# A change to a kernel

A Trainium2 kernel in Tile. Each change is traced through the code before it is run; then its result is given, and at the end why.

## The inputs

From the reference program:

~~~python
D_MODEL = 1024
BATCH = 1
SEQ = 512
DEPTH = 1
HEAD_DIM = 64
BLK = 128
NEG_INF = -1e30
SWA_WINDOW = 128
A_Q_HEADS = 4
A_KV_HEADS = 2
A_GROUP = A_Q_HEADS // A_KV_HEADS
A_COLS = (A_Q_HEADS + 2 * A_KV_HEADS) * HEAD_DIM
DILATED_PAIRS = ((128, 1), (512, 4), (2048, 16))
B_N_GROUPS = len(DILATED_PAIRS)
B_HEADS_PER_GROUP = 4
B_HEADS = B_N_GROUPS * B_HEADS_PER_GROUP
B_COLS = 3 * B_HEADS * HEAD_DIM
SEQ_ALIGN = BLK * max(d for _, d in DILATED_PAIRS)
C_HEADS = 8
C_NOPE = 64
C_ROPE = 32
C_V = 64
Q_LORA = 256
KV_LORA = 128
ROPE_THETA = 10000.0
C_COLS = Q_LORA + KV_LORA + C_ROPE
N_IN = A_COLS + B_COLS + C_COLS
D_MIX = A_Q_HEADS * HEAD_DIM + B_HEADS_PER_GROUP * HEAD_DIM + C_HEADS * C_V
N_BUCKETS = 32
MAX_DISTANCE = 2048
N_BIAS_HEADS = A_Q_HEADS + B_HEADS
N_GROUPS = 4
EXPERTS_PER_GROUP = 8
N_EXPERTS = N_GROUPS * EXPERTS_PER_GROUP
TOP_K = 2
D_EXPERT = 256
ROW_BLK = 256
DEEPNORM_ALPHA = (2 * DEPTH) ** 0.25
DEEPNORM_BETA = (8 * DEPTH) ** -0.25
def setup_inputs(seed=0):
    out = dict(first_inputs(seed))
    for name, value in second_inputs(seed + 1).items():
        if name != "x":
            out[name + "_2"] = value
    return out
def setup_inputs(seed=0):
    import zlib
    import numpy as np
    out = dict(_drawn_inputs(seed))
    spreads = {}
    factors = {'sinks': 8.0,
     'rel_bias': 3.714,
     'mla_q_norm': 7.32,
     'mla_kv_norm': 3.995,
     'b_route_group': 4.434,
     'b_route_expert': 3.605,
     'norm_cross_2': 8.0,
     'norm_mem_2': 8.0,
     'norm_ffn_2': 2.768,
     'ev_attn_qk_gain_2': 8.0,
     'ev_mlstm_gain_2': 5.754,
     'od_na_qk_gain_2': 8.0,
     'od_na_rpb_2': 7.076,
     'od_diff_qk_gain_2': 7.369,
     'od_diff_lambda_2': 3.546,
     'od_diff_gain_2': 7.238,
     'ca_qk_gain_2': 8.0}
    for name, (base, spread) in spreads.items():
        noise = np.random.default_rng([zlib.crc32(name.encode()), seed]).standard_normal(out[name].shape)
        drawn = base * np.exp(spread * noise) if base else spread * noise
        out[name] = jnp.asarray(drawn.astype(out[name].dtype))
    for name, factor in factors.items():
        out[name] = (out[name] * factor).astype(out[name].dtype)
    return out
~~~

## The kernel

This version passes the check below. Parts that the changes do not touch are left out, as marked.

~~~python
import heapq
import itertools
import math
import numpy as np
import concourse.bass as bass
import concourse.tile as tile
from concourse import mybir
from concourse.bass import ds
F32 = mybir.dt.float32
F32R = mybir.dt.float32r
BF16 = mybir.dt.bfloat16
I32 = mybir.dt.int32
U32 = mybir.dt.uint32
AF = mybir.ActivationFunctionType
OP = mybir.AluOpType
AX = mybir.AxisListType
PSUM = bass.MemoryType.PSUM
DRAM = bass.MemoryType.DRAM
T, D, NT, KD = 512, 1024, 4, 8
NEG = -1e30
ALPHA = 2.0 ** 0.25
NE, CAP, DE = 32, 64, 256
SLOTS = NE * CAP
# ... lines 24 to 33 stand in the diff
    large = 16 + (np.log(d / np.float32(16)) / np.float32(math.log(2048 / 16)) * np.float32(16)).astype(np.int32)
    return np.where(dist < 16, dist, np.minimum(large, 31))
def _t5_bi(rel):
    n = np.abs(rel)
    d = np.maximum(n, 1).astype(np.float32)
    large = np.minimum(8 + (np.log(d / np.float32(8)) / np.float32(math.log(128 / 8)) * np.float32(8)).astype(np.int32), 15)
    return np.where(rel > 0, 16, 0) + np.where(n < 8, n, large)
def make_consts():
# ... lines 42 to 61 left out
    def oh(dist, ok, step, bucket=_t5_uni):
        o = np.zeros((128, len(dist)), f)
        b = bucket(np.maximum(dist, 0) * step)
        for i, (bb, k) in enumerate(zip(b, ok)):
# ... lines 66 to 122 left out
def layout(i):
# ... lines 124 to 152 left out
    gu = np.concatenate([i["w_expert_gate"][0], i["w_expert_up"][0]], 2).reshape(NE, 2, 4, 128, 512)
    a["w_gu"] = np.ascontiguousarray(gu.transpose(0, 1, 3, 2, 4)).reshape(NE, 2, 128, 2048)
    dn = i["w_expert_down"][0].reshape(NE, 2, 128, 1024)
# ... lines 156 to 179 left out
    for l in range(2):
# ... lines 181 to 186 left out
        cw = np.concatenate([i["ffn_conv_w_2"][l], i["ffn_conv_b_2"][l][None]], 0).reshape(4, 2, NPAIR, 128)
        a[f"cw{l}"] = np.ascontiguousarray(cw.transpose(3, 2, 1, 0)).reshape(128, -1)
        dn = i["ffn_w_down_2"][l].reshape(NPAIR, 128, 2, 512)
# ... lines 190 to 195 left out
    return bass.AP(tensor=ap.tensor, offset=ap.offset, ap=[[0, 128], [1, n]])
# ... lines 197 to 200 left out
def weave(*streams):
    live = [[0.0, g, r] for g, r in streams]
    while live:
        live.sort(key=lambda s: s[0])
        for i, s in enumerate(live):
            c = next(s[1], None)
            if c is WAIT:
                continue
            for w in live[:i]:
                w[0] = s[0]
            if c is None:
                live.remove(s)
            else:
                s[0] += c / s[2]
                yield c
            break
        else:
            yield WAIT
def pipe(units):
    units = iter(units)
    active, more = [], True
    while more or active:
# ... lines 223 to 229 left out
        for a in list(active):
# ... lines 231 to 234 left out
            if r is None:
# ... lines 236 to 242 left out
class Norm:
    def __init__(self, P, gain, n=NT, delay=6.0):
        self.P, self.gain, self.n, self.T_, self.delay = P, gain, n, None, delay
        self.todo = {}
    def start(self):
        if self.T_ is None:
            self.g = self.P.row(self.gain)
            self.T_ = self.P.new_T(8, self.n * 128)
    def part(self, t, x):
        P, nc = self.P, self.P.nc
        self.start()
        xn = P.u(D)
        ss = P.s(1)
        nc.scalar.activation(xn, x, AF.Square, accum_out=ss)
        y = P.ms_eps(ss, D, 1e-6)
        nc.vector.scalar_tensor_tensor(xn, x, y, self.g, op0=OP.mult, op1=OP.mult)
        self.todo[t] = xn
        P.later(self.delay, lambda: self.need(t))
    def need(self, t):
        if t in self.todo:
            self.P.trans(self.todo.pop(t), self.T_, 0, 8, slice(t * 128, (t + 1) * 128))
class Route:
    def __init__(self, P):
        self.P, self.xh = P, None
    def start(self):
        P, nc, d = self.P, self.P.nc, self.P.d
        if self.xh is not None:
            return
        self.xh, self.xl, self.done = [None] * NT, [None] * NT, set()
        self.wr = P.u(8, 36)
        nc.gpsimd.dma_start(self.wr, d["w_r"].rearrange("p (k c) -> p k c", c=36))
        misc = P.u(1024)
        place = [0]
        def ld(src, n):
            t = misc[:, place[0]:place[0] + n]
            place[0] += n
            nc.gpsimd.dma_start(t, src)
            return t
        cst = lambda n: ld(d["consts"][:, COFF[n][0]:COFF[n][0] + COFF[n][1]], COFF[n][1])
        self.br = ld(bc(d["b_r"], 36), 36)
        self.iota, self.iota32, self.thr, self.goff, uf = (cst(n) for n in ("iota256", "iota32", "thr7", "goff", "upper"))
        bfs = P.rp.tile([128, 2, 128], BF16, name="bfs")
# ... lines 285 to 287 left out
        self.lg = P.at()[:, :NT * 64].rearrange("p (t c) -> p t c", t=NT)
    def part(self, t, x):
        P = self.P
        self.start()
        self.xh[t], self.xl[t] = P.u(D, dt=F32R), P.u(D, dt=F32R)
        P.later(8.0, lambda: self.logits(t, x))
    def logits(self, t, x):
        P, nc = self.P, self.P.nc
        xT = P.u(8, 128)
        for b in range(0, 8, 4):
# ... lines 298 to 308 stand in the diff
    def __init__(self, tc, d):
# ... lines 310 to 316 stand in the diff
    def run(self, gen):
        stuck = 0
        for c in gen:
            stuck = stuck + 1 if c is WAIT else 0
            assert stuck < 1000, "streams wait for each other"
            self.now += 0.5 if c is WAIT else c
            while self.queue and self.queue[0][0] <= self.now:
                heapq.heappop(self.queue)[2]()
    def until(self, delay):
        t = self.now + delay
# ... lines 327 to 331 left out
    def u(self, *shape, dt=F32, p=128):
        n = int(np.prod(shape))
        t = self.up.tile([128, 1032], dt, name="u", bufs=NU)[:p, :n]
        if len(shape) == 2:
            t = t.rearrange("p (a b) -> p a b", b=shape[1])
        elif len(shape) == 3:
            t = t.rearrange("p (a b c) -> p a b c", b=shape[1], c=shape[2])
        elif len(shape) == 4:
            t = t.rearrange("p (a b c e) -> p a b c e", b=shape[1], c=shape[2], e=shape[3])
# ... lines 341 to 347 stand in the diff
    def s2(self):
        return self.hp.tile([128, 128], F32, name="s2", bufs=2)
    def mm(self):
        return self.ps.tile([128, 512], F32, name="mm", bufs=4)
    def at(self):
        return self.ps.tile([128, 512], F32, name="at", bufs=4)
# ... lines 354 to 358 left out
    def row(self, ap, n=D):
# ... lines 360 to 362 left out
    def copy(self, out, in_):
        self.flip ^= 1
        if self.flip:
            self.nc.scalar.activation(out, in_, AF.Copy)
        else:
            self.nc.vector.tensor_copy(out, in_)
    def split(self, h, l, src, scale=None):
        nc = self.nc
        if scale is None:
            nc.scalar.activation(h, src, AF.Copy)
            nc.vector.tensor_sub(l, src, h)
        else:
            nc.scalar.activation(h, src, AF.Copy, scale=scale)
            nc.vector.scalar_tensor_tensor(l, src, scale, h, op0=OP.mult, op1=OP.subtract)
    def wraw(self, ap):
        t = self.wp.tile([128, 1024], F32, name="wr", bufs=NR)
# ... lines 379 to 389 stand in the diff
        return [(h[:, j * cw:(j + 1) * cw], l[:, j * cw:(j + 1) * cw]) for j in range(m)]
    def load(self, aps, kt, cw):
        kc = min(kt, 1024 // cw)
        parts = []
        for ap in aps:
            for k in range(0, kt, kc):
                m = min(kc, kt - k)
                raw = self.wraw(ap[:, k * cw:(k + m) * cw] if len(ap.shape) == 2 else ap[:, k:k + m])
                parts += self.wsplit(raw, m, cw)
        return parts
    def mm3(self, out, sh, sl, mh, ml, first, last):
        mm = self.nc.tensor.matmul
        mm(out, sl, mh, start=first, stop=False)
        mm(out, sh, ml, start=False, stop=False)
        mm(out, sh, mh, start=False, stop=last)
    def rsqrt(self, v):
        nc = self.nc
        y, t = self.s(*v.shape[1:], p=v.shape[0]), self.s(*v.shape[1:], p=v.shape[0])
        nc.vector.tensor_scalar(y.bitcast(I32), v.bitcast(I32), -0.5, 1597463007.0, op0=OP.mult, op1=OP.add)
        one = len(v.shape) == 2 and v.shape[1] == 1
        for i in range(3):
            if one:
                nc.vector.scalar_tensor_tensor(t, y, v, y, op0=OP.mult, op1=OP.mult)
                nc.vector.scalar_tensor_tensor(y, t, (-3.0, -12.0, -768.0)[i], y, op0=OP.add, op1=OP.mult)
            else:
                nc.vector.scalar_tensor_tensor(t, y, -0.5, y, op0=OP.mult, op1=OP.mult)
                nc.vector.tensor_mul(t, t, v)
                nc.vector.scalar_tensor_tensor(y, t, 1.5, y, op0=OP.add, op1=OP.mult)
        if one:
            nc.vector.tensor_scalar(y, y, -1.0 / 8192, None, op0=OP.mult)
        return y
    def ms_eps(self, ss, n, eps):
        v = self.s(*ss.shape[1:])
        self.nc.vector.tensor_scalar(v, ss, 1.0 / n, eps, op0=OP.mult, op1=OP.add)
        return self.rsqrt(v)
    def new_T(self, kt=8, n=T):
        m = 1024 // n
        return tuple([self.u(m, n, dt=F32R) for _ in range(kt // m)] for _ in range(2))
    def trans(self, src, T_, k0, nb, sl):
        nc = self.nc
        for b0 in range(0, nb, 4):
# ... lines 431 to 434 left out
            m = T_[0][0].shape[1]
            for b in range(0, b1 - b0, m):
                i = (k0 + b0 + b) // m
                self.split(T_[0][i][:, :, sl], T_[1][i][:, :, sl], tp[:, b:b + m])
    def trans_k(self, srcs, T_, k, perm=None):
        tp = self.at()
        for t in range(NT):
            self.nc.tensor.transpose(tp[:, t * 128:(t + 1) * 128], srcs[t], self.ident)
        h, l = self.tk(T_, k)
        if perm:
            h, l, tp = perm(h), perm(l), tp.rearrange("p (j r c) -> p j r c", j=4, c=16)
        for t in range(NT) if perm else (0,):
            if perm:
                self.split(h[:, t], l[:, t], tp[:, t])
            else:
                self.split(h, l, tp)
    def tk(self, T_, k, sl=slice(None)):
        m = next(x for x in T_[0] if x is not None).shape[1]
        return T_[0][k // m][:, k % m, sl], T_[1][k // m][:, k % m, sl]
    def tm(self, T_, ws, cw, tiles, sink, tok=None, need=None):
        for t in tiles:
            if need:
                need(t)
            o = self.mm()
            for k, w in enumerate(ws):
                h, l = self.tk(T_, k)
                if tok:
                    h, l = tok(h, t), tok(l, t)
                else:
                    h, l = h[:, t * 128:(t + 1) * 128], l[:, t * 128:(t + 1) * 128]
                self.mm3(o[:, :cw], h, l, *w, k == 0, k == len(ws) - 1)
                if k % 2 and k < len(ws) - 1:
                    yield 2 * c3(cw)
            sink(t, o[:, :cw])
            yield 2 * c3(cw)
    def fm(self, T_, ws, m, sink, need=None):
        o = self.mm()
        sw = slice(m * 128, (m + 1) * 128)
        for n in range(2 if need else 1):
            sl = slice(n * 256, (n + 1) * 256) if need else slice(None)
            if need:
                need(2 * n)
                need(2 * n + 1)
            for k, (wh, wl) in enumerate(ws):
                self.mm3(o[:, sl], wh[:, sw], wl[:, sw], *self.tk(T_, k, sl), k == 0, k == len(ws) - 1)
                if k % 2 and k < len(ws) - 1:
                    yield 2 * c3(256 if need else T)
        sink(o)
        yield 2 * c3(256 if need else T)
    def jobs(self, js):
        w = js[0][0]()
        for i, (_, go) in enumerate(js):
# ... lines 487 to 493 stand in the diff
        ws = [self.load([w[n, c]], 4, 512) for n, c in todo[:1]]
        for i, (n, c) in enumerate(todo):
            if i + 1 < len(todo):
                ws.append(self.load([w[todo[i + 1][0], todo[i + 1][1]]], 4, 512))
            if c == order[0]:
                os = [self.mm() for _ in range(NT)]
            for t in range(NT):
                while ready and not ready(c, t):
                    yield WAIT
                for k in range(4):
                    self.mm3(os[t], *self.tk(T_, c * 4 + k, slice(t * 128, (t + 1) * 128)), *ws[i][k],
                             k == 0 and c == order[0], k == 3 and c == order[-1])
                if c == order[-1]:
                    x = X[t][:, n * 512:(n + 1) * 512]
                    if alpha is None:
# ... lines 509 to 522 stand in the diff
        nc.vector.tensor_scalar(m, mv[:, 0:1], -1.0, None, op0=OP.mult)
        nc.scalar.activation(x, x, AF.Identity, bias=m)
        nc.vector.tensor_scalar(v, mv[:, 1:2], 1e-5, None, op0=OP.add)
        y = self.rsqrt(v)
        nc.vector.scalar_tensor_tensor(x, x, y, g, op0=OP.mult, op1=OP.mult)
        eng.tensor_add(x, x, b)
    def attn(self, nh, N, score, v, dv, out, bias=None, sink=None, lse=None, fin=None):
        nc = self.nc
        nm, l = lse if lse is not None else (self.s(nh), self.s(nh))
        buf = self.u(1024)
        p, pt = (b.rearrange("p (a n) -> p a n", n=N) for b in (buf[:, 0:nh * N], buf[:, nh * N:2 * nh * N]))
        sv = self.at()[:, :nh * N].rearrange("p (a n) -> p a n", n=N)
        cost = sum(score(sv[:, i], i) for i in range(nh))
        if bias is not None:
# ... lines 537 to 541 left out
        if sink is not None:
            nc.vector.tensor_tensor(nm, nm, sink, op=OP.max)
        if bias is not None:
            nc.vector.tensor_scalar(nm, nm, -1.0, None, op0=OP.mult)
        for i in range(nh):
            nc.scalar.activation(p[:, i], sv[:, i] if bias is None else p[:, i], AF.Exp, bias=nm[:, i:i + 1],
                                 accum_out=l[:, i:i + 1])
        if sink is not None:
# ... lines 550 to 554 left out
        o = yield from self.pv(p, buf[:, nh * N:2 * nh * N], v, dv)
# ... lines 556 to 558 left out
        if fin:
            fin()
        yield 0.22 * nh * N / 128, 0
    def pv(self, p, pt, v, dv):
# ... lines 563 to 566 left out
        tp = self.at()[:, :len(blocks) * 128].rearrange("p (b n) -> p b n", n=128)
        for j, (i, b) in enumerate(blocks):
            nc.tensor.transpose(tp[:, j], p[:, i, b * 128:(b + 1) * 128], self.ident)
        self.copy(pt, tp)
        yield 0.11 * len(blocks), 0
        o = self.at()[:, :nh * dv].rearrange("p (h e) -> p h e", e=dv)
        for j, (i, b) in enumerate(blocks):
# ... lines 574 to 581 left out
    def q_stack(self, dst_e, dst_o, src, scale=None):
        nc = self.nc
        for d, a, b in ((dst_e, 0, 64), (dst_o, 64, 0)):
            if scale is None:
                nc.scalar.activation(d[a:a + 64], src[a:a + 64], AF.Copy)
                nc.vector.tensor_sub(d[b:b + 64], src[a:a + 64], d[a:a + 64])
            else:
                s = scale if isinstance(scale, float) else scale[a:a + 64]
                nc.scalar.activation(d[a:a + 64], src[a:a + 64], AF.Copy, scale=s)
                nc.vector.scalar_tensor_tensor(d[b:b + 64], src[a:a + 64], s, d[a:a + 64],
                                               op0=OP.mult, op1=OP.subtract)
    def k_stack(self, h_e, h_o, l_e, l_o, src, scale=None):
# ... lines 594 to 620 left out
        nc.gpsimd.dma_start(rep, bass.AP(tensor=a.tensor, offset=a.offset, ap=[[0, 128], [L, nh], [1, L]]))
        a = rep[:, :, :]
        return bass.AP(tensor=a.tensor, offset=a.offset + 127, ap=[[nh * L - 1, 128], [L, nh], [1, cols]])
# ... lines 624 to 635 left out
    def first_mixer(self, start, done, side):
        nc, d = self.nc, self.d
        hT = self.new_T()
        xs = [self.u(D) for _ in range(NT)]
# ... lines 640 to 656 left out
        mT = [None] * 4, [None] * 4
# ... lines 658 to 684 left out
        qkc, qs, ks_, ready = [], [], [], set()
# ... lines 686 to 745 left out
        def tms(name, cw, vs, tok=None):
# ... lines 747 to 761 left out
        def band(g, p, t, bias):
# ... lines 763 to 765 left out
            kv = lambda h: p if g == 0 else h
# ... lines 767 to 831 left out
        def together():
# ... lines 833 to 835 left out
            rows = [self.u(T, p=4) for _ in range(4)]
            mx = rows[3]
            for g in range(3):
# ... lines 839 to 841 left out
                self.copy(rows[g].rearrange("p (t i) -> p t i", t=4) if g == 0 else
# ... lines 843 to 853 left out
            for i, (a, perm) in enumerate(((rows[0], 0), (rows[1], 1), (rows[2], 1), (mx, 0), (mx, 1))):
# ... lines 855 to 866 left out
            for g in (0, 2, 1):
                for f in range(2):
# ... lines 869 to 872 left out
                    if g == 0:
                        nc.scalar.activation(a, tp.rearrange("p t i -> p (t i)"), AF.Copy)
# ... lines 875 to 879 left out
            for f in range(2):
                self.split(*self.tk(mT, 2 + f), acc[:, f])
                have.add(2 + f)
        X = [self.u(D) for _ in range(NT)]
        def output():
            start()
# ... lines 886 to 895 stand in the diff
            yield from side()
            yield from output()
        yield from weave((chain(), 1.0), (attention(), RATE_M1))
        return X
    def expert_rows(self):
        nc = self.nc
        self.yd = self.dp.tile([SLOTS + 64 * MAXOVER, D], F32, name="yd")
        z = self.u(D)
        nc.gpsimd.memset(z, 0.0)
# ... lines 905 to 917 stand in the diff
            if k == 3:
                yield 1.7, 0
        a = self.u(2, 512, p=64)
        gl, gs = a[:, 0], a[:, 1]
        nc.scalar.activation(gl, g[64:128], AF.Copy)
        nc.vector.tensor_add(gs, g[0:64], gl)
        sl, h = gl[:, 0:256], gl[:, 256:512]
        nc.scalar.activation(sl, gs[:, 0:256], AF.Silu)
        nc.vector.tensor_mul(h, sl, gs[:, 256:512])
        yield 1.7, 0
        wd = [dw() for _ in range(2)]
        for j in range(2):
            nc.sync.dma_start(wd[j], dn[:, j * 1024:(j + 1) * 1024])
        tp = self.at()[:, 0:128].rearrange("p (k s) -> p k s", s=64)
        for k in range(2):
            nc.tensor.transpose(tp[:, k], h[:, k * 128:(k + 1) * 128], self.ident[0:64, 0:64])
        hs = self.hp.tile([128, 2, 64], F32, name="hs", bufs=2)
        nc.scalar.activation(hs, tp, AF.Copy)
        yield 0.2, 0
        y = self.u(D, p=64)
        for n in range(2):
            o = self.mm()
            sn = slice(n * 512, (n + 1) * 512)
            for k in range(2):
                nc.tensor.matmul(o[0:64], hs[:, k], wd[k][:, sn], start=(k == 0), stop=(k == 1))
            if n:
                nc.vector.tensor_copy(y[:, sn], o[0:64])
            else:
                nc.scalar.activation(y[:, sn], o[0:64], AF.Copy)
        nc.gpsimd.dma_start(dst, y)
        yield 3.5, 0
    def gather(self, oh, xh, xl, n, xs):
        nc = self.nc
        for k in range(8):
            g = self.at()[:, :n * 128].rearrange("p (a m) -> p a m", a=2)
            for p, x in enumerate((xh, xl)):
                for t in range(NT):
                    nc.tensor.matmul(g[:, p], x[t][:, k * 128:(k + 1) * 128], oh(t), start=(t == 0), stop=(t == NT - 1))
            self.copy(xs[k // 2][:, k % 2].rearrange("p e a s -> p a e s"), g.rearrange("p a (e s) -> p a e s", s=64))
            yield 0.86
    def new_xs(self, n):
        return [self.u(2, n, 2, 64, dt=F32R) for _ in range(4)]
# ... lines 960 to 967 left out
    def route(self, r):
# ... lines 969 to 1012 left out
        nc.vector.tensor_tensor(prod, e1h, bcol(pre[:, 0:NT], 2, 2), op=OP.mult)
# ... lines 1014 to 1025 left out
        nc.vector.tensor_tensor(prod, e1h, oe.unsqueeze(1).unsqueeze(1).to_broadcast([128, NT, 2, 32]), op=OP.mult)
# ... lines 1027 to 1029 left out
        nc.vector.scalar_tensor_tensor(dm, f2(eid), 64.0, f2(rank), op0=OP.mult, op1=OP.add)
        nc.vector.scalar_tensor_tensor(do, f2(obs), 64.0, f2(rank), op0=OP.mult, op1=OP.add)
        nc.vector.tensor_scalar(do, do, float(SLOTS - 64), None, op0=OP.add)
# ... lines 1033 to 1035 left out
        r.slot = sm("slot", NT * 2)
        nc.vector.tensor_add(r.slot, dm, do)
        r.sloti = sm("sloti", NT * 2, dt=I32)
        nc.vector.tensor_copy(r.sloti, r.slot)
# ... lines 1040 to 1055 left out
        r.gate, dv, s1 = sm("gate", NT, 2), sm("dv", NT, 1), sm("s1", NT, 1)
# ... lines 1057 to 1060 left out
        nc.vector.tensor_mul(r.gate[:, :, 0:1], s1, pg)
        nc.vector.tensor_mul(r.gate[:, :, 1:2], r.gate[:, :, 0:1], dv)
        yield from self.until(8.0)
    def over(self, r, dw):
        nc, tc, d = self.nc, self.tc, self.d
        base = self.rp.tile([128, 1], F32, name="base")
        nc.vector.memset(base, float(SLOTS))
        n = nc.values_load(r.nbl[0:1, 0:1], min_val=0, max_val=MAXOVER)
        with tc.For_i(0, n, 1) as i:
            er = nc.sync.value_load(r.ebi[0:1, ds(i, 1)], min_val=0, max_val=NE - 1)
            df = self.s(NT * 2)
            nc.vector.tensor_scalar(df, r.slot, base, None, op0=OP.subtract)
            xs = self.new_xs(1)
            for _ in self.gather(self.onehot(r.iota[:, 0:64], df, 64), r.xh, r.xl, 1, xs):
# ... lines 1075 to 1081 stand in the diff
        return lambda k: xs[k // 2][:, k % 2, e].rearrange("p a s -> p (a s)")
    def moe(self, r, start, done):
        nc, d = self.nc, self.d
        ring, count = [self.u(1024) for _ in range(4)], itertools.count()
        dw = lambda: ring[next(count) % 4]
        def routing():
            for t in range(NT):
# ... lines 1089 to 1095 stand in the diff
                while begun[0] < 4 * (q - 1):
                    yield WAIT
                x = self.new_xs(4)
                yield from self.gather(self.onehot(r.iota, r.dg[:, q], 256), r.xh, r.xl, 4, x)
# ... lines 1100 to 1131 stand in the diff
        v3 = lambda a: a.rearrange("p (h e) -> p h e", e=e)
        sq = self.u(n * e)
        nc.scalar.activation(sq, o, AF.Square)
        ss = self.s(n)
        nc.vector.tensor_reduce(ss, v3(sq), AX.X, OP.add)
        y = self.ms_eps(ss, e, 1e-6)
        nc.vector.tensor_mul(v3(dst), v3(o), bcol(y, e, 2))
    def head_T(self, kn, dst, sl, scale):
        nc = self.nc
        tp = self.at().rearrange("p (b n) -> p b n", n=128)
        for h in range(4):
            nc.tensor.transpose(tp[:, h], kn[:, h * 128:(h + 1) * 128], self.ident)
        for i in range(2):
            nc.scalar.activation(dst[i][:, :, sl], tp[:, 2 * i:2 * i + 2], AF.Copy, scale=scale)
    def mem_norm(self, l):
        if l not in self.mem:
            N = self.mem[l] = Norm(self, self.d["norm_mem"][l:l + 1], n=2, delay=25.0)
            for t in range(2):
                m = self.u(D)
# ... lines 1151 to 1156 stand in the diff
        nc, d = self.nc, self.d
        kT = self.u(4, 256)
        kTs = [kT[:, 0:2], kT[:, 2:4]]
        v = self.u(2, 512)
        self.kv[l] = kT, v
        g = self.s(2)
        nc.gpsimd.dma_start(g, d[f"ca_g{l}"])
        N = self.mem_norm(l)
# ... lines 1165 to 1175 stand in the diff
            kvd = self.dp.tile([128, 2, 1024], F32, name="kv1")
            for i, x in enumerate((kT, v)):
                nc.gpsimd.dma_start(kvd[:, i], x.rearrange("p a b -> p (a b)"))
            self.kv[l] = kvd
    def cross(self, X, l, N, start, done):
        nc, d = self.nc, self.d
        yield from self.mem_kv(l)
        if isinstance(self.kv[l], tuple):
            kT, v = self.kv[l]
        else:
            kT, v = self.u(4, 256), self.u(2, 512)
            for i, x in enumerate((kT, v)):
                nc.gpsimd.dma_start(x.rearrange("p a b -> p (a b)"), self.kv[l][:, i])
        g, gs = self.s(2), self.s(1)
        nc.gpsimd.dma_start(g, d[f"ca_g{l}"])
        nc.vector.tensor_scalar(gs, g[:, 0:1], 128.0 ** -0.5, None, op0=OP.mult)
        qT = [self.u(2, T) for _ in range(2)]
        mT = self.new_T(4)
        have, outs = set(), set()
        def on_q(t, o):
            qn = self.u(512)
            self.head_rms(o, 4, 128, qn)
            def fn():
                self.head_T(qn, qT, slice(t * 128, (t + 1) * 128), gs)
                self.later(1.5, lambda: have.add(t))
            self.later(4.0, fn)
        def trans(y, t):
            yield 0, 2
            self.trans(y, mT, 0, 4, slice(t * 128, (t + 1) * 128))
            outs.add(t)
            yield 0.44, 0
        def units():
            for t in range(NT):
                while t not in have:
                    yield WAIT
                sl = slice(t * 128, (t + 1) * 128)
# ... lines 1212 to 1219 left out
        def chain():
            wo = [self.load([d[f"ca_o{l}"][0, 0]], 4, 512)]
            yield from self.tm(N.T_, self.load([d[f"ca_q{l}"][c] for c in range(2)], 4, 512), 512, range(NT), on_q, need=N.need)
            start()
            yield from self.proj(mT, d[f"ca_o{l}"], X, done=lambda t: done(t, X[t]), ready=lambda c, t: t in outs)
        yield from weave((chain(), 1.0), (pipe(units()), RATE_CA))
        return X
    def ffn(self, X, l, N, start, done):
        nc, d = self.nc, self.d
        cw = self.u(NPAIR, 2, 4)
        nc.gpsimd.dma_start(cw, d[f"cw{l}"].rearrange("p (i s j) -> p i s j", s=2, j=4))
        half = NPAIR // 2
        up = lambda i: self.load([d[f"up{l}"][i]], 8, 256)
        def down(hf, n):
            return [(hf, n, c) for c in range(0, half, 4)]
        def ldown(hf, n, c):
            k0 = hf * half + c
            kt = min(4, half - c)
            return self.load([d[f"down{l}"][n, k0:k0 + kt].rearrange("k p c -> p k c")], kt, 512)
        ws = up(0)
        for hf in range(2):
            gs = []
            for i in range(hf * half, (hf + 1) * half):
# ... lines 1243 to 1252 left out
                ws = w2
# ... lines 1254 to 1262 left out
            for j, (_, n, c) in enumerate(todo):
# ... lines 1264 to 1278 left out
                ws = w2
# ... lines 1280 to 1284 left out
    def trans_unit(self, srcs, mT, k, have, lag=0, perm=None):
# ... lines 1286 to 1291 left out
    def stack_q(self, srcs, scale=None, perm=None):
        nc = self.nc
        Q = self.u(2, T, dt=F32R)
        tp = self.at()
# ... lines 1296 to 1304 left out
    def stack_k(self, srcs, scale=None):
        nc = self.nc
        KH, KL = self.u(2, T, dt=F32R), self.u(2, T, dt=F32R)
        tp = self.at()
# ... lines 1309 to 1312 left out
    def even(self, X, N, start, done):
# ... lines 1314 to 1389 left out
        def qk(c):
            def go(w):
                dst = (qm if c < 2 else km)
# ... lines 1393 to 1412 left out
        def tms(name, cw, sink, need=None):
            return (lambda: self.load([d[name][c] for c in range(2)], 4, cw)), \
                (lambda w: self.tm(N.T_, w, cw, range(NT), sink, need=need))
        mT = [None] * 4, [None] * 4
        have = set()
        def chain():
# ... lines 1419 to 1421 left out
            yield from self.proj(mT, d["ev_out"], X, done=lambda t: done(t, X[t]),
                                 ready=lambda c, t: set(range(4 * c, 4 * c + 4)) <= have)
# ... lines 1424 to 1471 left out
        def mlstm():
# ... lines 1473 to 1476 left out
            def load(h):
                mb = self.u(2, T)
                a = md[:, :, :]
                nc.gpsimd.dma_start(mb, bass.AP(tensor=a.tensor, offset=a.offset + h * 2 * T, ap=[[0, 128], [T, 2], [1, T]]))
                return mb
# ... lines 1482 to 1500 left out
            def values(h, t):
# ... lines 1502 to 1512 left out
                dn = self.s(2)
# ... lines 1514 to 1565 left out
    def odd(self, X, N, start, done):
# ... lines 1567 to 1588 left out
        mT = [None] * 4, [None] * 4
        have, ready = set(), {}
        toks = {}
        def tok(j, c0, cw, need=None):
# ... lines 1593 to 1623 left out
        def chain():
# ... lines 1625 to 1628 left out
            yield from self.proj(mT, d["od_out"], X, done=lambda t: done(t, X[t]), order=[1, 0],
                                 ready=lambda c, t: set(range(4 * c, 4 * c + 4)) <= have)
# ... lines 1631 to 1672 left out
        def na_bias(p):
            a = self.na_rep[:, :, :]
            bias = [self.u(3, 256) for _ in range(2)]
            for i in range(2):
                for ty in range(3):
                    src = bass.AP(tensor=a.tensor, offset=a.offset + (2 * p + i) * 16 * 192 + 143 - 8 * ty,
# ... lines 1679 to 1694 left out
        full = lambda *ks: all(len(ready.get(k, ())) == NT for k in ks)
        def units():
# ... lines 1697 to 1715 left out
            for p in range(4):
# ... lines 1717 to 1727 left out
                yield self.trans_unit([oc[:, j].rearrange("p h e -> p (h e)") for j in range(4)], mT, p, have, 3,
                                      perm=lambda m: m.rearrange("p (r j c) -> p j r c", j=4, c=16))
                bias = nx
        yield from weave((chain(), 1.0), (pipe(units()), RATE_O))
        return X
    def all(self, stages, out, xin):
# ... lines 1734 to 1736 left out
                pass
            def part(s, t, x):
                nc.sync.dma_start(out[t * 128:(t + 1) * 128, :], x)
        st = []
        for s in stages:
            if s == "moe":
# ... lines 1743 to 1749 stand in the diff
        X = None
        if xin is not None:
            X = [self.u(D) for _ in range(NT)]
            for t in range(NT):
                nc.sync.dma_start(X[t], xin[t * 128:(t + 1) * 128, :])
                st[0].part(t, X[t])
        if stages[0] == "odd":
            self.odd_tables()
        for i, s in enumerate(stages):
            if list(stages[i + 1:i + 2]) == ["odd"]:
                self.later(100.0, self.odd_tables)
            nx = st[i + 1]
# ... lines 1762 to 1771 stand in the diff
                    self.expert_rows()
                X = yield from self.moe(st[i], nx.start, nx.part)
            elif s == "even":
                X = yield from self.even(X, st[i], nx.start, nx.part)
            elif s == "odd":
                X = yield from self.odd(X, st[i], nx.start, nx.part)
            elif s[:2] == "ca":
                X = yield from self.cross(X, int(s[2]), st[i], nx.start, nx.part)
            else:
                X = yield from self.ffn(X, int(s[3]), st[i], nx.start, nx.part)
def program(tc, d, out, stages=("m1", "moe", "even", "ca0", "ffn0", "odd", "ca1", "ffn1"), xin=None):
    nc = tc.nc
    P = Prog(tc, d)
    with tc.tile_pool(name="cst", bufs=1) as cst, tc.tile_pool(name="wp", bufs=1) as P.wp, \
            tc.tile_pool(name="sp", bufs=1) as P.sp, tc.tile_pool(name="rp", bufs=1) as P.rp, \
            tc.tile_pool(name="hp", bufs=1) as P.hp, \
            tc.tile_pool(name="up", bufs=1) as P.up, tc.tile_pool(name="ps", bufs=1, space=PSUM) as P.ps, \
            tc.tile_pool(name="dp", bufs=1, space=DRAM) as P.dp, \
            tc.manual_schedule(engines={mybir.EngineType.PE}):
        P.ident = cst.tile([128, 128], F32, name="ident")
        nc.sync.dma_start(P.ident, d["consts"][:, COFF["ident"][0]:COFF["ident"][0] + 128])
        P.run(P.all(stages, out, xin))
        P.flush()
def kernel(**inputs):
# ... lines 1796 to 1802 left out
    out = nc.dram_tensor("out_0", (T, D), F32, kind="ExternalOutput").ap()
# ... lines 1804 to 1806 left out
    return r.results[0]["out_0"].reshape(1, T, D)
~~~

## The check

Each version is built for the chip and then run in the instruction-level simulator with its race detector on. The run must end, and the outputs must be finite and agree with the reference within bounds. A version can fail by a data race, a semaphore race, a deadlock, NaN or inf, wrong values, a read of memory that it has not written, or a refusal by the build. The simulator fills memory that was never written with NaN and refuses most reads of bytes that still belong to an earlier tile. Tile gives a tile its slot at its first write; tiles of one tag take their slots in the order in which the code first writes them, while other ready work may be reordered; a deadlock over slots is found when the kernel is built.

## Change 1, to the kernel above

~~~diff
--- before.py
+++ after.py
@@ -24,10 +24,10 @@
 MAXOVER = 15
 DFF = 2816
 NPAIR = DFF // 128
-NU, NS, NR, NH, POOL_W = 33, 64, 4, 5, 4
+NU, NS, NB, NR, NH, POOL_W = 33, 128, 20, 4, 5, 4
 RATE_M1, DELAY_K, RATE_CA = 0.8, 4.0, 1.0
 RATE_G, RATE_L, RATE_O = 0.6, 0.6, 0.6
-HEADS_L = 3
+HEADS_L, MEM_AT = 3, 22
 LAM_INIT = 0.8 - 0.6 * math.exp(-0.3)
 def _t5_uni(dist):
     d = np.maximum(dist, 1).astype(np.float32)
@@ -298,11 +298,12 @@
             tp = P.at().rearrange("p (k n) -> p k n", n=128)
             for k in range(4):
                 nc.tensor.transpose(tp[:, k], x[:, (b + k) * 128:(b + k + 1) * 128], P.ident)
-            P.copy(xT[:, b:b + 4], tp)
+            nc.scalar.activation(xT[:, b:b + 4], tp, AF.Copy)
         def products():
             for k in range(8):
                 nc.tensor.matmul(self.lg[:, t, 0:36], xT[:, k], self.wr[:, k], start=(k == 0), stop=(k == 7))
-            P.split(self.xh[t], self.xl[t], x)
+            nc.scalar.activation(self.xh[t], x, AF.Copy)
+            (nc.vector if t == NT - 1 else nc.gpsimd).tensor_sub(self.xl[t], x, self.xh[t])
             self.done.add(t)
         P.later(2.0, products)
 class Prog:
@@ -310,7 +311,7 @@
         self.tc, self.nc, self.d = tc, tc.nc, d
         self.flip = self.wn = 0
         self.now, self.queue, self.seq = 0.0, [], 0
-        self.kv, self.mem = {}, {}
+        self.kv, self.mem, self.mem_w = {}, {}, {}
     def later(self, delay, fn):
         self.seq += 1
         heapq.heappush(self.queue, (self.now + delay, self.seq, fn))
@@ -341,7 +342,8 @@
         return t
     def s(self, *shape, dt=F32, p=128):
         n = int(np.prod(shape))
-        t = self.sp.tile([128, 32], dt, name="s", bufs=NS)[:p, :n]
+        t = (self.sp.tile([128, 8], dt, name="s", bufs=NS) if n <= 8 else
+             self.sp.tile([128, 32], dt, name="sb", bufs=NB))[:p, :n]
         if len(shape) == 2:
             t = t.rearrange("p (a b) -> p a b", b=shape[1])
         return t
@@ -379,11 +381,10 @@
         v = t[:, :int(np.prod(ap.shape[1:]))]
         self.nc.sync.dma_start(v if len(ap.shape) == 2 else v.rearrange("p (k c) -> p k c", c=ap.shape[2]), ap)
         return t
-    def wsplit(self, raw, m, cw):
+    def wsplit(self, raw, m, cw, hl=None):
         nc = self.nc
         n = m * cw
-        h = self.wp.tile([128, 1024], F32R, name="wh", bufs=NH)
-        l = self.wp.tile([128, 1024], F32R, name="wl", bufs=NH)
+        h, l = hl or (self.wp.tile([128, 1024], F32R, name=x, bufs=NH) for x in ("wh", "wl"))
         nc.scalar.activation(h[:, :n], raw[:, :n], AF.Copy)
         self.wn += 1
         (nc.gpsimd if self.wn % POOL_W == 0 else nc.vector).tensor_sub(l[:, :n], raw[:, :n], h[:, :n])
@@ -487,7 +488,7 @@
             w2 = js[i + 1][0]() if i + 1 < len(js) else None
             yield from go(w)
             w = w2
-    def proj(self, T_, w, X, alpha=None, done=None, order=None, ready=None):
+    def proj(self, T_, w, X, alpha=None, done=None, order=None, ready=None, half=None):
         nc = self.nc
         order = order or list(range(w.shape[1]))
         todo = [(n, c) for n in range(2) for c in order]
@@ -509,14 +510,17 @@
                         nc.vector.tensor_add(x, os[t], x)
                     else:
                         nc.vector.scalar_tensor_tensor(x, x, alpha, os[t], op0=OP.mult, op1=OP.add)
+                    if half:
+                        half(t, n)
                     if n and done:
                         done(t)
                 yield 4 * c3(512)
-    def layer_norm(self, x, g, b, eng):
-        nc = self.nc
-        st = self.s(2, 6)
-        for i in range(2):
-            nc.vector.bn_stats(st[:, i], x[:, i * 512:(i + 1) * 512])
+    def layer_norm(self, x, g, b, eng, st=None):
+        nc = self.nc
+        if st is None:
+            st = self.s(2, 6)
+            for i in range(2):
+                nc.vector.bn_stats(st[:, i], x[:, i * 512:(i + 1) * 512])
         mv = self.s(2)
         nc.vector.bn_aggr(mv, st)
         v, m = self.s(1), self.s(1)
@@ -886,10 +890,13 @@
             for t in range(NT):
                 nc.gpsimd.dma_start(X[t], d["x"][t * 128:(t + 1) * 128, :])
             g, b = self.row(d["ln1_g"]), self.row(d["ln1_b"])
+            st = [self.s(2, 6) for _ in range(NT)]
+            def half(t, n):
+                nc.vector.bn_stats(st[t][:, n], X[t][:, n * 512:(n + 1) * 512])
             def fin(t):
-                self.layer_norm(X[t], g, b, nc.gpsimd if t % 2 else nc.vector)
+                self.layer_norm(X[t], g, b, nc.gpsimd if t < 2 else nc.vector, st[t])
                 done(t, X[t])
-            yield from self.proj(mT, d["w_out"], X, alpha=ALPHA, done=fin, order=[1, 0],
+            yield from self.proj(mT, d["w_out"], X, alpha=ALPHA, done=fin, half=half, order=[1, 0],
                                  ready=lambda c, t: set(range(4 * c, 4 * c + 4)) <= have)
         def chain():
             yield from products()
@@ -905,13 +912,17 @@
         for r in range(SLOTS, SLOTS + 64 * MAXOVER, 128):
             m = min(128, SLOTS + 64 * MAXOVER - r)
             nc.gpsimd.dma_start(self.yd[r:r + m, :], z[0:m])
-    def expert(self, xs, gu, dn, dst, dw):
-        nc = self.nc
-        g = self.mm()
+    def gate_up(self, gu, slots=False):
         ws = []
         for c in range(2):
             for j in range(2):
-                ws += self.wsplit(self.wraw(gu[c][:, j * 1024:(j + 1) * 1024]), 2, 512)
+                hl = [self.u(1024, dt=F32R) for _ in range(2)] if slots else None
+                ws += self.wsplit(self.wraw(gu[c][:, j * 1024:(j + 1) * 1024]), 2, 512, hl)
+        return ws
+    def expert(self, xs, gu, dn, dst, dw, ws=None):
+        nc = self.nc
+        ws = ws or self.gate_up(gu)
+        g = self.mm()
         for k in range(8):
             nc.tensor.matmul(g, xs(k), ws[k][1], start=(k == 0), stop=False)
             nc.tensor.matmul(g, xs(k), ws[k][0], start=False, stop=(k == 7))
@@ -1075,7 +1086,7 @@
                 pass
             gu = [d["w_gu"][ds(er, 1), c].rearrange("a p f -> (a p) f") for c in range(2)]
             for _ in self.expert(self.pick(xs, 0), gu, d["w_dn"][ds(er, 1)].rearrange("a p f -> (a p) f"),
-                                 self.yd[ds(SLOTS + i * 64, 64), :], dw):
+                                 self.yd[ds(SLOTS + i * 64, 64), :], dw, self.gate_up(gu, True)):
                 pass
             nc.vector.tensor_scalar(base, base, 64.0, None, op0=OP.add)
     def pick(self, xs, e):
@@ -1089,7 +1100,13 @@
                 while t not in r.done:
                     yield WAIT
             yield from self.route(r)
-        yield from routing()
+        gu = lambda e: [d["w_gu"][e, c] for c in range(2)]
+        first = []
+        def ahead():
+            yield from self.mem_kv(1, True)
+            first.append(self.gate_up(gu(0)))
+        yield from weave((ahead(), 1.0), (routing(), 1.0))
+        self.over(r, dw)
         xs, begun, X = {}, [0], [self.u(D) for _ in range(NT)]
         def gathers():
             for q in range(8):
@@ -1100,32 +1117,31 @@
                 xs[q] = x
             for t in range(NT):
                 nc.gpsimd.tensor_add(X[t], r.xh[t], r.xl[t])
+                nc.scalar.activation(X[t], X[t], AF.Copy, scale=ALPHA)
         def units():
             for e in range(NE):
                 while e // 4 not in xs:
                     yield WAIT
                 begun[0] = e + 1
-                yield self.expert(self.pick(xs[e // 4], e % 4), [d["w_gu"][e, c] for c in range(2)], d["w_dn"][e],
-                                  self.yd[e * 64:(e + 1) * 64, :], dw)
+                if e == MEM_AT:
+                    self.mem_norm(0)
+                yield self.expert(self.pick(xs[e // 4], e % 4), gu(e), d["w_dn"][e],
+                                  self.yd[e * 64:(e + 1) * 64, :], dw, first.pop() if e == 0 else None)
         yield from weave((pipe(units()), 7.2), (gathers(), 1.8))
-        self.over(r, dw)
         start()
+        self.mem_load(0)
         g2, b2 = self.row(d["ln2_g"]), self.row(d["ln2_b"])
-        def combine():
-            for t in range(NT):
-                x = X[t]
-                ys = [self.u(D) for _ in range(2)]
-                for k in range(2):
-                    nc.gpsimd.indirect_dma_start(
-                        out=ys[k], out_offset=None, in_=self.yd[:, :],
-                        in_offset=bass.IndirectOffsetOnAxis(ap=r.sloti[:, 2 * t + k:2 * t + k + 1], axis=0))
-                nc.scalar.activation(ys[0], ys[0], AF.Copy, scale=r.gate[:, t, 0:1])
-                nc.vector.scalar_tensor_tensor(x, x, ALPHA, ys[0], op0=OP.mult, op1=OP.add)
-                nc.vector.scalar_tensor_tensor(x, ys[1], r.gate[:, t, 1:2], x, op0=OP.mult, op1=OP.add)
-                self.layer_norm(x, g2, b2, nc.gpsimd if t % 2 else nc.vector)
-                done(t, x)
-                yield 0.0
-        yield from weave((combine(), 1.0), (self.mem_kv(1, True), 1.0))
+        ys = [self.u(D) for _ in range(2 * NT)]
+        for i, y in enumerate(ys):
+            nc.gpsimd.indirect_dma_start(out=y, out_offset=None, in_=self.yd[:, :],
+                                         in_offset=bass.IndirectOffsetOnAxis(ap=r.sloti[:, i:i + 1], axis=0))
+        for t in range(NT):
+            x = X[t]
+            for k in range(2):
+                nc.vector.scalar_tensor_tensor(x, ys[2 * t + k], r.gate[:, t, k:k + 1], x, op0=OP.mult, op1=OP.add)
+            self.layer_norm(x, g2, b2, nc.gpsimd if t < NT - 1 else nc.vector)
+            done(t, x)
+        yield from self.mem_kv(0)
         return X
     def head_rms(self, o, n, e, dst):
         nc = self.nc
@@ -1151,6 +1167,8 @@
                 self.nc.gpsimd.dma_start(m, self.d["mem"][t * 128:(t + 1) * 128, :])
                 N.part(t, m)
         return self.mem[l]
+    def mem_load(self, l):
+        self.mem_w[l] = self.load([self.d[f"ca_kv{l}"][0, c] for c in range(2)], 4, 512)
     def mem_kv(self, l, park=False):
         if l in self.kv:
             return
@@ -1165,11 +1183,10 @@
         def on_k(t, o):
             kn = self.u(512)
             self.head_rms(o, 4, 128, kn)
-            self.later(6.0, lambda: self.head_T(kn, kTs, slice(t * 128, (t + 1) * 128), g[:, 1:2]))
-        w = d[f"ca_kv{l}"]
-        ld = lambda i: lambda: self.load([w[i, c] for c in range(2)], 4, 512)
+            self.later(6.0 if park else 16.0, lambda: self.head_T(kn, kTs, slice(t * 128, (t + 1) * 128), g[:, 1:2]))
+        ld = lambda i: lambda: self.load([d[f"ca_kv{l}"][i, c] for c in range(2)], 4, 512)
         yield from self.jobs([
-            (ld(0), lambda ws: self.tm(N.T_, ws, 512, range(2), on_k, need=N.need)),
+            (lambda: self.mem_w.pop(l, None) or ld(0)(), lambda ws: self.tm(N.T_, ws, 512, range(2), on_k, need=N.need)),
             (ld(1), lambda ws: self.tm(N.T_, ws, 512, range(2), lambda t, o: self.copy(v[:, t], o)))])
         if l and park:
             yield from self.until(6.0)
@@ -1743,7 +1760,8 @@
                 st.append(Route(self))
             elif s != "m1":
                 l = int(s[-1]) if s[-1].isdigit() else int(s == "odd")
-                st.append(Norm(self, d["norm_" + {"e": "mix", "o": "mix", "c": "cross", "f": "ffn"}[s[0]]][l:l + 1]))
+                st.append(Norm(self, d["norm_" + {"e": "mix", "o": "mix", "c": "cross", "f": "ffn"}[s[0]]][l:l + 1],
+                               delay=25.0 if s == "even" else 6.0))
             else:
                 st.append(None)
         st.append(Out())
@@ -1762,10 +1780,10 @@
             if s == "m1":
                 def side():
                     if "moe" in stages:
-                        yield from self.mem_kv(0)
+                        self.mem_norm(1)
+                    yield 0.0
                 if "moe" in stages:
                     self.later(70.0, self.expert_rows)
-                    self.later(150.0, lambda: self.mem_norm(0))
                 X = yield from self.first_mixer(nx.start, nx.part, side)
             elif s == "moe":
                 if i == 0:
~~~

### Trace

1. Hunks in order.
- Constants: `NS` 64→128, new `NB`=20, `MEM_AT`=22.
- `logits`: `xT` copy fixed on ScalarE; `xl` subtraction on GpSimd for t<3.
- `mem_w` dict.
- `s()`: tag "s" [128,8]×128, tag "sb" [128,32]×20.
- `wsplit`: optional `hl` tiles; tags "wh", "wl" otherwise.
- `proj`, `layer_norm`, `output`: `bn_stats` moved into `half`, tiles `st[t]`.
- `gate_up`, `expert`: weights split before `g = self.mm()`; "u" tiles inside `over`.
- `moe`: `ahead()` woven with routing; `over` moved before the gathers; `X` scaled early; `mem_norm(0)` at e=22; `mem_load(0)`; eight `ys`; `mem_kv(0)` last.
- `mem_kv`: longer `head_T` delay, preloaded weights.
- `all`: delay 25 for "even"; `side` calls `mem_norm(1)`.

2. SBUF. Tag "s" was 64×128 = 8192 bytes per partition. It is now 128×32 = 4096, plus "sb" 20×128 = 2560, total 6656. Use shrinks. PSUM tags are unchanged.

3. Can "sb" run out? Printed sizes above 8: `st` (12 elements). The four `st[t]` are written at n=0 and released by `bn_aggr` at n=1; in `moe` one `st` lives per `layer_norm`. That is at most four of 20. `df = self.s(NT * 2)` has 8 elements and fits "s". The sizes asked for in `attn` callers are left out.

4. Is `st[t]` complete before `bn_aggr`? `todo` = (0,1),(0,0),(1,1),(1,0); `order[-1]` = 0. At (0,0), for t=0..3, x's columns 0:512 are updated, then `half(t, 0)` writes `st[t][:, 0]`. At (1,0), `half(t, 1)` precedes `done(t)`. Both halves are written from final values.

5. Is the GpSimd `tensor_sub(self.xl[t], x, self.xh[t])` legal? All three operands are "u" tiles in SBUF. `wsplit` issues the same dtype form on GpSimd (F32R out, F32 and F32R in) whenever `self.wn % POOL_W == 0`. `xh[t]` is written one line earlier on ScalarE, a dependency on a tile that Tile orders.

6. Combine arithmetic. Old: x = ALPHA·x + g0·y0 + g1·y1. New: `X[t]` = ALPHA·(xh+xl), then k=0 adds `ys[2t]`·gate0, k=1 adds `ys[2t+1]`·gate1. `ys[i]` uses `sloti[:, i:i+1]`, and i = 2t+k matches the old index. Values agree up to rounding.

7. Moved `over`. It reads `r.nbl`, `r.ebi`, `r.slot`, `r.iota`, `r.xh`, `r.xl`; `weave` ends only after `routing()` ends, which ends in `self.until(8.0)`. Rows `SLOTS + i*64` are zeroed earlier by `expert_rows`, and the indirect gathers come after both writers. Two of the four `ring` tiles are now first written inside the loop, before being read there. With zero trips, the main experts write `wd[j]` by DMA before their matmuls.

8. Why `gate_up(gu, True)`? `first` holds expert 0's weights: 2×2 = 4 "wh" and 4 "wl" tiles, live across the loop; NH=5 leaves one each. Inside the loop `hl` supplies eight "u" tiles, so no "wh" or "wl" slot is requested there. "wr" is needed, and expert 0's raws are released by the splits already issued.

9. "wh" before the loop. `jobs` for layer 1: `ld(0)` has kt=4, cw=512, kc=2, so 2 aps × 2 = 4 tiles; `ld(1)` 4 more. Tile 5 takes the free slot, tiles 6–8 wait for K matmuls. Those need `N.T_` of `mem_norm(1)`, whose splits could be traced after the waiting `wsplit`. This prefetch of 4+4 tiles is the printed `jobs` form of the old code; the new question is timing. `side()` calls `mem_norm(1)` with delay 25, before `output()`, whose `proj` yields at least 16 times 4·c3(512). `c3` is left out. Only TensorE is under `manual_schedule`, so ScalarE and VectorE may run ready splits ahead of blocked ones. `gate_up(gu(0))` follows, waiting only on V matmuls already traced.

10. "u" slots during the loop (NU=33). Live: `xh`, `xl` 8, `misc` 1, `ring` 2; `wr` and `xT` are spent. Layer 1's `kT`, `v` are parked to DRAM and `mem[1].T_` is spent. Loop body: `xs` 4, one-hot tiles (lines left out), `hl` 8, `a` 1, `y` 1. About 25 plus one-hots. In the old position the same one-hots stood beside `X` (4) and layer-0 `kT`, `v` (2), without `hl`; net growth is 8−6 = 2, and one-hots die before the expert's matmuls.

11. Can a deferred callback land inside the loop body? `over` drains generators with `pass`; the queue is popped in `run` and possibly `until`. `self.later(6.0, head_T)` for layer 1 fires by the end of `until(6.0)`, before the park DMA reads `kT`. The body of `until` is partly left out, as in the old use.

12. `mem_norm(0)` at e=22. It adds `g` 1, `m` 2, `xn` 2, `T_` = 2×(8//4) = 4. Gathers: q=7 waits for `begun` ≥ 24, so up to three `xs` groups could be traced (12). Live: 8+1+4+12 = 25, plus `a`, `y` of two experts 4, plus `xn` 2 → 31, plus one-hots. Groups are released as experts finish: at `begun`=24 group 5 is on its last expert. `T_` is written about 25 units later, when group 5 is gone. `X` then replaces `xh`, `xl` pairwise. Tight, but likely each wait points backward in trace order.

13. Combine phase. Live: `X` 4, norm row 1, `g2`, `b2` 2, `ys` 8, `mem[0].T_` 4, `xn` 4, `kT`, `v` 2, `kn` 2: 27; `ring` and `xh`, `xl` are gone. `ys` die in the vector updates. This fits in 33.

14. `mem_load(0)` holds 4 "wh" tiles until `mem_kv(0)`; `self.mem_w.pop(l, None)` returns them. Between the two no other load is traced. `ld(1)` then waits on K matmuls, whose `T_` comes through `need`; `todo.pop` makes a later callback a no-op.

15. Late `head_T` (delay 16). `kn` is an SBUF tile, so no PSUM bank is held. `on_k` frees `o` through `head_rms`. `kT` is first read in `cross` for ca0, after the whole "even" stage. `self.kv[0]` is set, so `cross` returns early from `mem_kv`. `g` occupies one of 128 "s" slots.

16. Delay 25 for "even". `Norm.need(t)` forces the transposes on demand through `need=N.need`; whether every first consumer in `even` passes `need` lies in left-out lines. `self.T_` exists from `start()`.

17. Weighing. No printed line shows a certain fault: values match, new names are written before reading, space shrinks. Ranked possibilities: a "u" slot deadlock at steps 10 or 12, then an early read of `N.T_` in `even`. The riskiest new access is expert 0's held "wh"/"wl" tiles across the dynamic loop, closed by `self.gate_up(gu, True)`. The forecast is a pass.

Verdict before the run: it passes the check (chance of passing: 62 in 100).

### Result

The version passed the check.

## Why change 1 passed

A near version deadlocked:

~~~text
DeadlockException: Deadlock detected!
Tile wh_3985 (needed by I-3866, BassTileLoopBlock from kernel.py::1079) is waiting for a slot of tag 'wh' (without tag= or offset=, a tile's tag is its name) of pool 'wp' (bufs=5); only 4 of that tag's slots are held (by wh_3828, wh_3834, wh_3840, wh_3846), but this control-flow block can't start until as many are free as its body uses.
If the tiles on a line above must be live at the same time, raise bufs= for their tag or give some of them another tag.
  line 1820, in kernel: with tile.TileContext(nc) as tc:
~~~

From that version to this one (the hunks that bear on the fault; 4 others are left out):

~~~diff
--- before.py
+++ after.py
@@ -381,9 +382,8 @@
         self.nc.sync.dma_start(v if len(ap.shape) == 2 else v.rearrange("p (k c) -> p k c", c=ap.shape[2]), ap)
         return t
-    def wsplit(self, raw, m, cw):
+    def wsplit(self, raw, m, cw, hl=None):
         nc = self.nc
         n = m * cw
-        h = self.wp.tile([128, 1024], F32R, name="wh", bufs=NH)
-        l = self.wp.tile([128, 1024], F32R, name="wl", bufs=NH)
+        h, l = hl or (self.wp.tile([128, 1024], F32R, name=x, bufs=NH) for x in ("wh", "wl"))
         nc.scalar.activation(h[:, :n], raw[:, :n], AF.Copy)
         self.wn += 1
@@ -913,9 +913,10 @@
             m = min(128, SLOTS + 64 * MAXOVER - r)
             nc.gpsimd.dma_start(self.yd[r:r + m, :], z[0:m])
-    def gate_up(self, gu):
+    def gate_up(self, gu, slots=False):
         ws = []
         for c in range(2):
             for j in range(2):
-                ws += self.wsplit(self.wraw(gu[c][:, j * 1024:(j + 1) * 1024]), 2, 512)
+                hl = [self.u(1024, dt=F32R) for _ in range(2)] if slots else None
+                ws += self.wsplit(self.wraw(gu[c][:, j * 1024:(j + 1) * 1024]), 2, 512, hl)
         return ws
     def expert(self, xs, gu, dn, dst, dw, ws=None):
@@ -1086,5 +1087,5 @@
             gu = [d["w_gu"][ds(er, 1), c].rearrange("a p f -> (a p) f") for c in range(2)]
             for _ in self.expert(self.pick(xs, 0), gu, d["w_dn"][ds(er, 1)].rearrange("a p f -> (a p) f"),
-                                 self.yd[ds(SLOTS + i * 64, 64), :], dw):
+                                 self.yd[ds(SLOTS + i * 64, 64), :], dw, self.gate_up(gu, True)):
                 pass
             nc.vector.tensor_scalar(base, base, 64.0, None, op0=OP.add)
~~~

The tightest place is `self.over(r, dw)`, now traced between `first.append(self.gate_up(gu(0)))` and `first.pop() if e == 0`. Expert 0's split weights hold 2×2 = 4 "wh" and 4 "wl" slots of `NH` = 5 across the `For_i` loop, and their last readers are expert 0's matmuls after it.

The deciding rule comes from the message: a control-flow block "can't start until as many are free as its body uses". In the near version the body fell to `ws = ws or self.gate_up(gu)` and asked for four "wh" tiles with one slot free. The holders `wh_3828`, `wh_3834`, `wh_3840` and `wh_3846` are likely expert 0's tiles. They are released only after the loop, so `wh_3985` waited for ever.

This version passes `self.gate_up(gu, True)`. Then `hl = [self.u(1024, dt=F32R) for _ in range(2)] if slots else None` and `h, l = hl or (...)` put the body's eight weight tiles on tag "u", and the loop asks for no "wh" or "wl" slot. In the kernel before the change, `over` ran after all experts, with no split weights held.

The pass shows that `NU` = 33 absorbs the eight extra tiles at build. No run on the chip is shown.

The trace in hindsight. Step 8 decided it: four held "wh" and "wl" tiles of five, closed by `self.gate_up(gu, True)`. 

Step 10 relied on one-hots dying early, while the message's rule concerns what the loop body uses; its count of 25 plus unprinted one-hots was not made by that rule. Step 13's 27 leaves out the eight `T_` tiles of the "even" `Norm`, written after delay 25 or on `need`.

Steps 3, 9, 10, 11, 12 and 16 rested on left-out lines (`attn` callers, `c3`, `onehot`, `until`, `pipe`, `even`). The pass settles the slot doubts of steps 9, 10 and 12, and in the simulator the early `N.T_` read of step 16.

To carry over. When a change moves a `For_i` loop or prefetches tiles ahead of it, count per tag the slots held across the loop by tiles read only afterwards, and check the free slots against what the body uses, as here for "wh" and "wl".
